# Forward pass of transformer blocks with sparse attention, retention and gated feed-forward

A Trainium2 kernel in Tile, and a series of changes to it. Each change is traced through the code, then its result is given.

The kernel runs transformer blocks over 512 tokens and 1024 features, keeping most product operands as pairs of a rounded high part and a remainder; `mm3` multiplies such pairs with three Tensor engine products. Weights arrive through `Stream`, which loads units in the order of `SPEC`, and `get` asserts that each name matches. SBUF tiles come from one pool, with a slot count per tag in `BUFS` and one slot for each `const` tile, and PSUM tiles use the tags `mm`, `s`, `t` and `o`, eight banks in all. Scalar and Vector engines empty PSUM, GpSimd takes some elementwise work, and Tile places the semaphores and slot waits. `weave` traces a side generator such as `nsa` or `retention` first and then queues projection work behind chosen products of it.

## The inputs

The reference program's inputs, by name, type and shape:

~~~text
x: float32 [1, 512, 1024]
norm_mix_w: float32 [1, 1024]
w_in: float32 [1, 1024, 6424]
cmp_pe_k: float32 [1, 32, 64]
cmp_w1_k: float32 [1, 2048, 256]
cmp_w2_k: float32 [1, 256, 64]
cmp_pe_v: float32 [1, 32, 64]
cmp_w1_v: float32 [1, 2048, 256]
cmp_w2_v: float32 [1, 256, 64]
w_nsa_branch: float32 [1, 512, 1024]
ret_gn_w: float32 [1, 4, 256]
w_ret_branch: float32 [1, 1024, 1024]
w_mix_out: float32 [1, 1024, 1024]
norm_ffn_w: float32 [1, 1024]
w_ffn_up: float32 [1, 1024, 5632]
ffn_conv_w: float32 [1, 3, 5632]
ffn_conv_b: float32 [1, 5632]
w_ffn_down: float32 [1, 2816, 1024]
norm_final_w: float32 [1024]
p_2: float32 [2, 1, 512, 256]
norm_mix_g_2: float32 [2, 1024]
w_in_2: float32 [2, 1024, 6656]
pool_w_2: float32 [2, 4, 128, 128]
pool_scale_2: float32 [2, 512]
conv_w_2: float32 [2, 3, 512]
q_norm_g_2: float32 [2, 64]
k_norm_g_2: float32 [2, 64]
lam_q1_2: float32 [2, 64]
lam_k1_2: float32 [2, 64]
lam_q2_2: float32 [2, 64]
lam_k2_2: float32 [2, 64]
sub_norm_g_2: float32 [2, 128]
w_pool_out_2: float32 [2, 512, 1024]
w_conv_out_2: float32 [2, 512, 1024]
w_attn_out_2: float32 [2, 512, 1024]
w_o_2: float32 [2, 1024, 1024]
norm_mlp_g_2: float32 [2, 1024]
w_up_2: float32 [2, 1024, 4096]
w_down_2: float32 [2, 4096, 1024]
norm_ple_g_2: float32 [2, 1024]
w_ple_gate_2: float32 [2, 1024, 1024]
w_ple_proj_2: float32 [2, 256, 1024]
~~~

## The kernel

This version passes the check below. Parts that the changes do not touch are left out, as marked.

~~~python
import math
from contextlib import ExitStack
import numpy as np
import concourse.bass as bass
import concourse.tile as tile
from concourse import mybir
from concourse.masks import make_identity
from concourse._compat import with_exitstack
F32 = mybir.dt.float32
F32R = mybir.dt.float32r
AF = mybir.ActivationFunctionType
ALU = mybir.AluOpType
AX = mybir.AxisListType
S = 512
D = 1024
EPS = 1e-6
NEG = -1e30
FFN_TILES = 22
FFN_GROUPS = (8, 8, 6)
N_CMP = 31
VEC = {}
def _vec_layout():
    n = 0
    def put(name, cols):
        nonlocal n
        VEC[name] = n
        n += cols
# ... lines 28 to 44 left out
    return n
N_VEC = _vec_layout()
IN_Q, IN_KV, IN_GATE = 0, 512, 1280
IN_RQ, IN_RK, IN_RV, IN_RG, IN_GM = 1304, 1816, 2328, 3352, 4376
def _spec():
    out = []
    def fm(name, w, r0, nk, c0):
        out.append((name, nk * 128, ("fm", w, r0, nk, [c0])))
    def tm(name, w, cols):
        c = sum(n for _, n in cols)
        k0 = 0
        for nk in (4, 4) if c <= 256 else (3, 3, 2):
            out.append((name, nk * c, ("tm", w, k0 * 128, nk, cols)))
            k0 += nk
    def kv(j):
        return (IN_KV + 128 * j, 128)
    tm("C", "w_in", [kv(0), kv(1)])
    tm("A", "w_in", [kv(2), kv(4), (IN_GATE, 24)])
    tm("B", "w_in", [kv(3), kv(5)])
    for c, t in enumerate("kv"):
        for u in range(4):
            out.append((f"w1{t}", 1024, ("tm", "cmp_w1_" + t, u * 512, 4, [(0, 256)])))
        tm(f"q{c}", "w_in", [(64 * h, 64) for j in (2 * c, 2 * c + 1) for h in (j, j + 4)])
    for h in range(4):
        fm(f"rq{h}", "w_in", 0, 8, IN_RQ + 128 * h)
        fm(f"rk{h}", "w_in", 0, 8, IN_RK + 128 * h)
        tm(f"rv{h}", "w_in", [(IN_RV + 256 * h, 256)])
        tm(f"rg{h}", "w_in", [(IN_RG + 256 * h, 256)])
    for f in range(8):
        fm(f"ga{f}", "w_in", 0, 8, IN_GM + 128 * f)
        fm(f"gb{f}", "w_in", 0, 8, IN_GM + 1024 + 128 * f)
        fm(f"ret{f}", "w_ret_branch", 0, 8, 128 * f)
        if f % 2 == 0:
            out.append((f"nsa{f}", 1024, ("fm", "w_nsa_branch", 0, 4, [128 * f, 128 * f + 128])))
    for f in range(8):
        fm(f"mix{f}", "w_mix_out", 0, 8, 128 * f)
    j0 = 0
    for gi, n in enumerate(FFN_GROUPS):
        for j in range(j0, j0 + n):
            fm(f"ug{j}", "w_ffn_up", 0, 8, 128 * j)
            fm(f"uv{j}", "w_ffn_up", 0, 8, 128 * (FFN_TILES + j))
        for f in range(8):
            fm(f"dn{gi}_{f}", "w_ffn_down", 128 * j0, n, 128 * f)
        j0 += n
    for i in range(2):
        w = ("w_in_2", i)
        for c in range(2):
            tm(f"k{i}_{c}", w, [(2560 + 256 * c, 256)])
            tm(f"q{i}_{c}", w, [(2048 + 256 * c, 256)])
            tm(f"v{i}_{c}", w, [(3072 + 256 * c, 256)])
            if c == 0:
                for g in range(4):
                    fm(f"a{i}_{g}", w, 0, 8, 128 * g)
            for g in (0,) if c == 0 else (1, 2, 3):
                fm(f"cx{i}_{g}", w, 0, 8, 512 + 128 * g)
                fm(f"cc{i}_{g}", w, 0, 8, 1536 + 128 * g)
# ... lines 101 to 119 left out
SPEC = _spec()
def _lay_out(inputs):
    def arr(w):
        if isinstance(w, tuple):
            return inputs[w[0]][w[1]]
        return inputs[w][0]
    def rows(a, r0, nk):
        return a[r0 : r0 + 128 * nk].reshape(nk, 128, a.shape[1])
# ... lines 128 to 130 left out
    for _, n, (kind, w, r0, nk, cols) in SPEC:
# ... lines 132 to 142 left out
        elif kind == "two":
            o = 0
            for x in w:
                a = rows(arr(x), 0, 4)
                dst[:, o : o + 512] = a[:, :, cols[0] : cols[0] + 128].transpose(1, 0, 2).reshape(128, 512)
                o += 512
        else:
            a = rows(arr(w), r0, nk)
            c = n // nk
# ... lines 152 to 159 left out
    def put(name, a):
        a = np.asarray(a).reshape(-1, 128).T
        v[:, VEC[name] : VEC[name] + a.shape[1]] = a
# ... lines 163 to 180 left out
def _constants():
# ... lines 182 to 194 left out
    def table(half, theta):
        inv = np.power(f(theta), -np.arange(half, dtype=f) / f(half)).astype(f)
        ang = (t[:, None] * inv[None, :]).astype(f)
        return np.cos(ang).astype(f), np.sin(ang).astype(f)
    co, si = table(8, 500000.0)
    c["k_rope"] = np.stack([co, si]).reshape(2, 4, 128, 8).transpose(2, 0, 1, 3).copy()
    co, si = table(64, 10000.0)
    c["k_rrope"] = np.stack([np.concatenate([co.T, co.T]), np.concatenate([-si.T, si.T])]).astype(f)
    dec = np.zeros((4, 128, 512), f)
    for h in range(4):
        lg = math.log1p(-(2.0 ** (-5.0 - h)))
        e = np.arange(512)[None, :] - p[:, None]
        dec[h] = np.where(e >= 0, np.exp(lg * np.maximum(e, 0)) * 128.0**-0.5, 0)
    c["k_decay"] = dec
    cnt = np.ones((128, 4, 16), f)
    for g, w in enumerate((2, 4, 8, 16)):
        cnt[:, g, :] = (w / np.minimum(np.arange(16) + 1, w))[None, :]
    c["k_cnt"] = cnt
    return c
BUFS = dict(
    KHL=8, VV=4, TK=6, QQ=2, TR=2, DD=2, RQ=8, RV=6, RG=4, OA=4, SU=2, PT=4,
    XH=8, XL=8, WR=3, WH=3, WL=3, rr=2, c4=24, cs=3,
)
OPT = dict(plan=[((0,), (0,), (0, 0.01)), ((4, 1), (1,), (0, 0.01)), ((5, 2), (2,), (0, 0.01)), ((6, 3), (3,), (0, 0.01)), ((7,), (), (0, 1))], **{"or": ("TK", "RQ", "KHL", "KHL")}, ps=dict(mm=2, s=2, t=3, o=1), w0=(0, 1), w1=(0, 0.01), w2=(0, 0.01), scale="VVVV", wlo=lambda name, u: False)
class Split:
    def __init__(self):
        self.h = []
        self.l = []
@with_exitstack
def tile_two_blocks(ctx: ExitStack, tc: tile.TileContext, a: dict, out: bass.AP, stop: str = ""):
    nc = tc.nc
    pool = ctx.enter_context(tc.tile_pool(name="pool", bufs=1))
    psum = ctx.enter_context(tc.tile_pool(name="psum", bufs=1, space=bass.MemoryType.PSUM))
    PS_BUFS = OPT["ps"]
    count = [0]
    def tl(tag, dt=F32, shape=(128, 512)):
        count[0] += 1
        return pool.tile(list(shape), dt, tag=tag, bufs=BUFS[tag], name=f"{tag}_{count[0]}")
    def const(name, shape, dt=F32):
        return pool.tile(list(shape), dt, tag=name, bufs=1, name=name)
    def ps(tag):
        count[0] += 1
        return psum.tile([128, 512], F32, tag=tag, bufs=PS_BUFS[tag], name=f"ps_{tag}_{count[0]}")
    def wide(tag, dt=F32):
        return tl(tag, dt, (128, 1280))
    class Halves:
        def __init__(self, tag, dt=F32):
            self.tag, self.dt, self.left = tag, dt, []
        def __call__(self):
            if not self.left:
                w = wide(self.tag, self.dt)
                self.left = [w[:, 0:512], w[:, 512:1024]]
            return self.left.pop(0)
    class Turns:
        def __init__(self, *tags):
            self.tags, self.n = tags, 0
        def __call__(self):
            self.n += 1
            return ps(self.tags[self.n % len(self.tags)])
    V, A, G = nc.vector, nc.scalar, nc.gpsimd
    class PE:
        last = None
        behind = None
        def _done(self, ins):
            if self.behind is not None:
                tc.add_manual_dep(
                    ins.ins, self.behind.name,
                    mybir.DependencyInfo(mybir.DependencyClass.NoSync, mybir.DependencyReason.DATA),
                    reason="order of the products",
                )
                self.behind = None
            self.last = ins.ins
        def matmul(self, *args, **kw):
            self._done(nc.tensor.matmul(*args, **kw))
        def transpose(self, *args, **kw):
            self._done(nc.tensor.transpose(*args, **kw))
    T = PE()
    def tt(eng, o, x, y, op):
        eng.tensor_tensor(o, x, y, op=op)
    def act(o, x, func=AF.Copy, **kw):
        A.activation(o, x, func, **kw)
    def stt(o, x, s, y, op0, op1, eng=None):
        (eng or V).scalar_tensor_tensor(o, x, s, y, op0=op0, op1=op1)
    def f32(x):
        return x.bitcast(F32)
    def split(hi, lo, src, col=None):
        if col is None:
            act(hi, src)
            tt(V, lo, src, f32(hi), ALU.subtract)
        else:
            act(hi, src, scale=col)
            stt(lo, src, col, f32(hi), ALU.mult, ALU.subtract)
    class Stream:
        def __init__(self):
            self.at = []
            o = 0
            for _, n, _ in SPEC:
                self.at.append(o)
                o += 128 * n
            self.raw = {}
            self.conv = {}
            self.n_dma = 0
            self.n_conv = 0
            self.n = 0
        def _dma(self, upto):
            while self.n_dma < min(upto, len(SPEC)):
                u = self.n_dma
                n = SPEC[u][1]
                r = tl("WR", F32, (128, 1024))
                w = a["w_all"]
                src = bass.AP(tensor=w.tensor, offset=w.offset + self.at[u], ap=[[n, 128], [1, n]])
                nc.sync.dma_start(r[:, :n], src)
                self.raw[u] = r
                self.n_dma += 1
        def _conv(self, upto):
            while self.n_conv < min(upto, len(SPEC)):
                u = self.n_conv
                self._dma(u + 1)
# ... lines 313 to 321 left out
        def get(self, name, n=1):
            i = self.n
            self._conv(i + 3)
            got = []
            for _ in range(n):
                assert SPEC[self.n][0] == name, (SPEC[self.n][0], name)
                got.append(self.conv.pop(self.n))
                self.n += 1
            return got if n > 1 else got[0]
    ws = Stream()
    def mm3(o, l, r, start, stop):
        T.matmul(o, l[0], r[0], start=start, stop=False)
        T.matmul(o, l[0], r[1], start=False, stop=False)
        T.matmul(o, l[1], r[0], start=False, stop=stop)
    def fm(o, unit, X, nk=8, off=0, start=True, stop=True, k0=0):
        for k in range(nk):
            c = slice((off + k) * 128, (off + k + 1) * 128)
            mm3(o, (unit[0][:, c], unit[1][:, c]), (X.h[k0 + k], X.l[k0 + k]), start and k == 0, stop and k == nk - 1)
    def tm(name, cols, X, evac, new=lambda: ps("mm")):
        ks = (4, 4) if cols <= 256 else (3, 3, 2)
        units = ws.get(name, len(ks))
        w = []
        for u, nk in zip(units, ks):
            wh, wl = (x[:, : nk * cols].rearrange("p (k c) -> p k c", k=nk) for x in u)
            w += [(wh[:, k, :], wl[:, k, :]) for k in range(nk)]
        for t in range(4):
            o = new()
            sl = slice(128 * t, 128 * t + 128)
            for k in range(8):
                mm3(o[:, :cols], (X.h[k][:, sl], X.l[k][:, sl]), w[k], k == 0, k == 7)
            evac(t, o)
# ... lines 353 to 364 left out
    def vcol(name, k=0):
        c = VEC[name] + k
        return vec[:, c : c + 1]
    X = Split()
    def x_tiles():
        return tl("XH", F32R), tl("XL", F32R)
    class Stats:
        def __init__(self, tmp="RV", n=8):
            self.n, self.i, self.acc, self.tmp = n, 0, None, tmp
        def add(self, x, col=None):
            kw = {} if col is None else {"scale": col}
            if self.acc is None:
                self.acc = tl("DD")
                act(self.acc, x, AF.Square, **kw)
            else:
                sq = tl(self.tmp)
                act(sq, x, AF.Square, **kw)
                tt(G if self.i < self.n - 2 else V, self.acc, self.acc, sq, ALU.add)
            self.i += 1
        def sums(self):
            o = ps("o")
            for t in range(4):
                T.matmul(o[:, 2 * t : 2 * t + 2], self.acc[:, 128 * t : 128 * t + 128], ones[:, 0:2], start=True, stop=True)
            return o[:, 0:8].rearrange("p (t two) -> p t two", two=2)[:, :, 0]
    def c4(n=16):
        return tl("c4", F32, (128, 16))[:, :n]
    def rsqrt_mean(sums, n, d):
        m = c4(n)
        V.tensor_scalar(m, sums, 1.0 / d, EPS, op0=ALU.mult, op1=ALU.add)
        r = c4(n)
        tt(G, r, m, nhalf[:, :n], ALU.pow)
        return r
    def row_of(r):
        dg = tl("RV")
        d3 = dg.rearrange("p (t c) -> p t c", t=4)
        tt(V, d3, ident[:, None, :].to_broadcast([128, 4, 128]), r[:, :, None].to_broadcast([128, 4, 128]), ALU.mult)
        o = ps("o")
        T.matmul(o, ones, dg, start=True, stop=True)
        row = tl("rr")
        act(row, o)
        return row
    xs = []
    st = Stats()
    nc.scalar.dma_start(vec, a["vec"])
    new_x = Halves("PT")
    for k in range(8):
        x = new_x()
        (nc.sync if k % 2 == 0 else nc.scalar).dma_start(x, a["xT"][k])
        xs.append(x)
        if k == 1:
# ... lines 415 to 427 left out
    for k in range(8):
# ... lines 429 to 432 left out
        st.add(xs[k])
    r1 = rsqrt_mean(st.sums(), 4, D)
    r1h = c4(4)
    V.tensor_scalar(r1h, r1, 0.5, None, op0=ALU.mult)
    r1row = row_of(r1)
    tt(V, cosr, cosr, r1row, ALU.mult)
    tt(V, sinr, sinr, r1row, ALU.mult)
    def token_pairs():
        return [tl("TK").rearrange("p (t c) -> p t c", t=2) for _ in range(2)]
    def evac_scaled(dst, r):
        def f(t, o):
            act(dst[t // 2][:, t % 2, :], o[:, :256], scale=r[:, t : t + 1])
        return f
    tokc = token_pairs()
    early = Turns("mm", "s", "mm", "s", "s")
    tm("C", 256, X, evac_scaled(tokc, r1), early)
    toka = token_pairs()
    gates = const("gates", (128, 4, 24))
    ev = evac_scaled(toka, r1)
    def evac_a(t, o):
        ev(t, o)
        act(gates[:, t, :], o[:, 256:280], AF.Tanh, scale=r1h[:, t : t + 1])
    tm("A", 280, X, evac_a, early)
    V.tensor_scalar(gates, gates, 0.5, 0.5, op0=ALU.mult, op1=ALU.add)
    def do_rope(tok):
        for half in range(2):
            v4 = tok[half].rearrange("p t (h c) -> p t h c", c=64)
            x1, x2 = v4[:, :, :, 0:8], v4[:, :, :, 8:16]
            tmp = tl("RV")[:, :256].rearrange("p (a t h c) -> p a t h c", a=4, t=2, h=4)
            shape = [128, 2, 4, 8]
            co = rope[:, 0, 2 * half : 2 * half + 2, None, :].to_broadcast(shape)
            si = rope[:, 1, 2 * half : 2 * half + 2, None, :].to_broadcast(shape)
            tt(V, tmp[:, 0], x1, co, ALU.mult)
            tt(V, tmp[:, 1], x2, si, ALU.mult)
            tt(V, tmp[:, 2], x1, si, ALU.mult)
            tt(V, tmp[:, 3], x2, co, ALU.mult)
            tt(V, x1, tmp[:, 0], tmp[:, 1], ALU.subtract)
            tt(V, x2, tmp[:, 2], tmp[:, 3], ALU.add)
    def transposed(tok, c0):
        o = ps("t")
        for t in range(4):
            T.transpose(o[:, 128 * t : 128 * t + 128], tok[t // 2][:, t % 2, c0 : c0 + 128], ident)
        return o
    VV = [tl("VV", F32R).rearrange("p (b c) -> p b c", b=4) for _ in range(4)]
    def evac_b(t, o):
        src = o[:, :256].rearrange("p (b c) -> p b c", b=4)
        col = r1[:, t : t + 1]
        act(VV[t][:, :, 0:64], src, scale=col)
        stt(VV[t][:, :, 64:128], src, col, f32(VV[t][:, :, 0:64]), ALU.mult, ALU.subtract)
    tm("B", 256, X, evac_b)
    kch = const("kch", (128, 2, 32), F32R)
    kcl = const("kcl", (128, 2, 32), F32R)
    vcs = const("vcs", (64, 2, 128), F32R)
    G.memset(f32(kch), 0.0)
    G.memset(f32(kcl), 0.0)
    BH = []
    for ti in range(2):
        o = transposed(tokc, 128 * ti)
        new_pt, new_su = Halves("PT"), Halves("SU")
        raw = [new_pt(), new_pt()]
        raw = [r[:, : 8 * 62].rearrange("p (j c) -> p j c", j=8) for r in raw]
        for g in range(2):
            t2 = new_su()
            b = 64 * g
            act(t2[0:64, :], o[b : b + 64, :])
            V.tensor_copy(t2[64:128, 0:511], o[b : b + 64, 1:512])
            view = t2.rearrange("p (c s) -> p s c", s=16)
            for half in range(2):
                tt(
                    G if half else V,
                    raw[half][:, :, 31 * g : 31 * g + 31],
                    view[:, 0:16:2, half : half + 31],
                    pe[:, ti, 8 * half : 8 * half + 8, None].to_broadcast([128, 8, 31]),
                    ALU.add,
                )
        bh = []
        for half in range(2):
            h = tl("RQ", F32R)[:, : 8 * 62].rearrange("p (j c) -> p j c", j=8)
            lo = tl("RQ", F32R)[:, : 8 * 62].rearrange("p (j c) -> p j c", j=8)
            split(h, lo, raw[half])
            bh.append((h, lo))
        BH.append(bh)
    tokq = []
    for ti in range(2):
        o = ps("s")
        for u in range(4):
            unit = ws.get("w1" + "kv"[ti])
            wh = unit[0][:, :1024].rearrange("p (k c) -> p k c", k=4)
            wl = unit[1][:, :1024].rearrange("p (k c) -> p k c", k=4)
            for kk in range(4):
                j = 4 * u + kk
                bh, bl = BH[ti][j // 8]
                mm3(o[:62, :256], (bh[:, j % 8, :], bl[:, j % 8, :]), (wh[:, kk, :], wl[:, kk, :]), j == 0, j == 15)
        hp = o[:62, :256]
        s1 = tl("RV")[:62, :256]
        act(s1, hp, AF.Square)
        V.tensor_scalar(s1, s1, 0.044715, 1.0, op0=ALU.mult, op1=ALU.add)
        tt(V, s1, s1, hp, ALU.mult)
        act(s1, s1, AF.Tanh, scale=math.sqrt(2.0 / math.pi))
        hg = tl("RV")[:62, :256]
        stt(hg, s1, 1.0, hp, ALU.add, ALU.mult)
        tq = token_pairs()
        tm(f"q{ti}", 256, X, evac_scaled(tq, r1))
        do_rope(tq)
        tokq.append(tq)
        o = ps("t")
        for i in range(2):
            T.transpose(o[:, 64 * i : 64 * i + 62], hg[:, 128 * i : 128 * i + 128], ident[:62, :62])
        oT = o[:, 0:128].rearrange("p (i c) -> p i c", i=2)
        if ti == 0:
            hT = tl("RV")[:, :124].rearrange("p (i c) -> p i c", i=2)
            act(hT, oT[:, :, :62], scale=0.5)
            o = ps("s")
            for i in range(2):
                T.matmul(o[:, :62], w2k[:, i, :], hT[:, i, :], start=i == 0, stop=i == 1)
            src = o[:, :62].rearrange("p (g c) -> p g c", g=2)
            split(kch[:, :, 0:31], kcl[:, :, 0:31], src)
        else:
            hT = tl("RV")[:, :128].rearrange("p (i g c) -> p i g c", i=2, g=2)
            G.memset(hT, 0.0)
            for i in range(2):
                act(hT[:, i, :, 0:31], oT[:, i, :62].rearrange("p (g c) -> p g c", g=2), scale=0.5)
            o = ps("s")
            for g in range(2):
                for i in range(2):
                    T.matmul(o[:32, 64 * g : 64 * g + 64], hT[:, i, g, :], w2v[:, i, :], start=i == 0, stop=i == 1)
                split(vcs[0:32, g, 0:64], vcs[0:32, g, 64:128], o[:32, 64 * g : 64 * g + 64])
                act(vcs[32:64, g, :], f32(vcs[0:32, g, :]))
    do_rope(toka)
    KH, KL = {}, []
    for b in range(2):
        o = transposed(toka, 128 * b)
        lo = tl("KHL", F32R)
        for g in range(2):
            h = tl("KHL", F32R)
            s0 = slice(64 * g, 64 * g + 64)
            s1 = slice(64 - 64 * g, 128 - 64 * g)
            act(h[s0], o[s0])
            act(h[s1], o[s0])
            tt(V, lo[s0], o[s0], f32(h[s0]), ALU.subtract)
            KH[b, g] = h
        KL.append(lo)
    OA = [tl("OA") for _ in range(4)]
    starts = (0, 128, 384, 768)
    def nsa(*pairs):
        for pair in pairs:
            o = transposed(tokq[pair // 2], 128 * (pair % 2))
            Q = []
            for g in range(2):
                q = tl("QQ", F32R)
                s0 = slice(64 * g, 64 * g + 64)
                s1 = slice(64 - 64 * g, 128 - 64 * g)
                act(q[s0], o[s0])
                tt(V, q[s1], o[s0], f32(q[s0]), ALU.subtract)
                Q.append((q, s0))
            yield
            for g in range(2):
                h = pair + 4 * g
                q, hs = Q[g]
                o = ps("s")
                sc3 = o[:, 0:128].rearrange("p (i c) -> p i c", i=4)
                for i in range(4):
                    qs = slice(128 * i, 128 * i + 128)
                    T.matmul(sc3[:, i, :], q[:, qs], kch[:, g, :], start=True, stop=False)
                    T.matmul(sc3[:, i, :], q[hs, qs], kcl[hs, g, :], start=False, stop=True)
                sc = tl("cs", F32, (128, 4, 32))
                G.memset(sc[:, :, 31:32], 0.0)
# ... lines 600 to 602 left out
                V.tensor_reduce(mx, scv, axis=AX.X, op=ALU.max)
                tt(V, scv, scv, mx[:, :, None].to_broadcast([128, 4, 31]), ALU.subtract)
                act(scv, scv, AF.Exp, scale=0.125)
                sm = c4(4)
                V.tensor_reduce(sm, scv, axis=AX.X, op=ALU.add)
# ... lines 608 to 611 left out
                def probs(b):
                    P = wide("SU")
                    nm, sm = c4(4), c4(4)
                    for i in range(4):
                        n = 128 * (i + 1)
                        o = ps("s")
                        qs = slice(128 * i, 128 * i + 128)
                        T.matmul(o[:, :n], q[:, qs], KH[b, g][:, :n], start=True, stop=False)
                        T.matmul(o[:, :n], q[hs, qs], KL[b][hs, :n], start=False, stop=True)
                        p = P[:, starts[i] : starts[i] + n]
                        V.tensor_tensor_reduce(
                            out=p, in0=o[:, :n], in1=mask[:, 512 - n :], scale=-0.125, scalar=3.0e38,
                            op0=ALU.add, op1=ALU.min, accum_out=nm[:, i : i + 1],
                        )
                        act(p, p, AF.Exp, scale=-1.0, bias=nm[:, i : i + 1], accum_out=sm[:, i : i + 1])
                    V.reciprocal(sm, sm)
                    tt(V, sm, sm, gates[:, :, 3 * h + 1 + b], ALU.mult)
                    for i in range(4):
                        p = P[:, starts[i] : starts[i] + 128 * (i + 1)]
                        e = OPT["scale"][i]
                        if e == "A":
                            act(p, p, scale=sm[:, i : i + 1])
                        else:
                            (V if e == "V" else G).tensor_scalar(p, p, sm[:, i : i + 1], None, op0=ALU.mult)
                    return P
                def flip(P):
                    ph, pl = wide("PT", F32R), wide("PT", F32R)
                    out = []
                    for kt in range(4):
                        n = 512 - 128 * kt
                        o = ps("t")
                        for i in range(kt, 4):
                            c = starts[i] + 128 * kt
                            T.transpose(o[:, 128 * (i - kt) : 128 * (i - kt) + 128], P[:, c : c + 128], ident)
                        c = starts[3 - kt]
                        split(ph[:, c : c + n], pl[:, c : c + n], o[:, :n])
                        out.append((ph[:, c : c + n], pl[:, c : c + n]))
                    return out
                P0 = probs(0)
                yield
                o = ps("t")
                for i in range(4):
                    T.transpose(o[0:32, 128 * i : 128 * i + 128], sc[:, i, :], ident)
                ch = tl("KHL", F32R)
                split(ch[0:32], ch[32:64], o[0:32])
                yield
                acc = ps("o")
                T.matmul(acc, vcs[:, g, :], ch[0:64], start=True, stop=False)
                for b in range(2):
                    P = P0 if b == 0 else probs(1)
                    yield
                    PT = flip(P)
                    yield
                    for kt in range(4):
                        vv = VV[kt][:, 2 * b + g, :]
                        c = slice(128 * kt, 512)
                        T.matmul(acc[:, c], vv, PT[kt][0], start=False, stop=False)
                        T.matmul(acc[:, c], vv, PT[kt][1], start=False, stop=b == 1 and kt == 3)
                    yield
                tmp = tl("KHL")
                act(tmp[0:64], acc[64:128])
                tt(V, OA[pair][64 * g : 64 * g + 64], acc[0:64], tmp[0:64], ALU.add)
                yield
    RQ = {}
    RV = {}
    RG = {}
    def ret_qk(name, h):
        def f():
            unit = ws.get(f"{name}{h}")
            o = ps("mm")
            fm(o, unit, X)
            t1 = tl("RG")
            sw = tl("RG")
            tt(V, t1, o, cosr, ALU.mult)
            act(sw[0:64], o[64:128])
            act(sw[64:128], o[0:64])
            tt(G, sw, sw, sinr, ALU.mult)
            tt(V, t1, t1, sw, ALU.add)
            hi, lo = tl("RQ", F32R), tl("RQ", F32R)
            split(hi, lo, t1)
            RQ[name, h] = (hi, lo)
        return f
    def ret_v(h):
        def f():
            vs = [(tl("RV", F32R).rearrange("p (t c) -> p t c", t=2), tl("RV", F32R).rearrange("p (t c) -> p t c", t=2)) for _ in range(2)]
            def evac(t, o):
                split(vs[t // 2][0][:, t % 2, :], vs[t // 2][1][:, t % 2, :], o[:, :256], r1[:, t : t + 1])
            tm(f"rv{h}", 256, X, evac)
            RV[h] = vs
        return f
    def ret_g(h):
        def f():
            gs = [tl("RG").rearrange("p (t c) -> p t c", t=2) for _ in range(2)]
            def evac(t, o):
                d = gs[t // 2][:, t % 2, :]
                act(d, o[:, :256], AF.Tanh, scale=r1h[:, t : t + 1])
                stt(d, d, 1.0, o[:, :256], ALU.add, ALU.mult)
            tm(f"rg{h}", 256, X, evac)
            RG[h] = gs
        return f
    OR = {}
    gnh = const("gnh", (128, 8))
    V.tensor_scalar(gnh, vec[:, VEC["gn_w"] : VEC["gn_w"] + 8], 0.5, None, op0=ALU.mult)
    def retention(h):
        dec = tl("DD")
        nc.gpsimd.dma_start(dec, a["k_decay"][h])
        q, k = RQ["rq", h], RQ["rk", h]
        PT = []
        raw, phw, plw = wide("SU"), wide("PT", F32R), wide("PT", F32R)
        for j in range(4):
            n = 512 - 128 * j
            c = starts[3 - j]
            js = slice(128 * j, 128 * j + 128)
            o = ps("s")
            mm3(o[:, :n], (k[0][:, js], k[1][:, js]), (q[0][:, 128 * j :], q[1][:, 128 * j :]), True, True)
            tt(V, raw[:, c : c + n], o[:, :n], dec[:, :n], ALU.mult)
            ph, pl = phw[:, c : c + n], plw[:, c : c + n]
            split(ph, pl, raw[:, c : c + n])
            PT.append((ph, pl))
            yield
        new_o = Halves("SU")
        os = [new_o().rearrange("p (t c) -> p t c", t=2) for _ in range(2)]
        mv = c4(8).rearrange("p (t c) -> p t c", t=4)
        for i in range(4):
            o = ps("t")
            for j in range(i + 1):
                sl = slice(128 * (i - j), 128 * (i - j) + 128)
                v = RV[h][j // 2]
                mm3(o[:, :256], (PT[j][0][:, sl], PT[j][1][:, sl]), (v[0][:, j % 2, :], v[1][:, j % 2, :]), j == 0, j == i)
            stats = c4(6)
            V.bn_stats(stats, o[:, :256])
            V.bn_aggr(mv[:, i, :], stats)
            stt(os[i // 2][:, i % 2, :], o[:, :256], mv[:, i, 0:1], RG[h][i // 2][:, i % 2, :], ALU.subtract, ALU.mult)
            yield
        m = c4(4)
        V.tensor_scalar(m, mv[:, :, 1], EPS, None, op0=ALU.add)
        rs = c4(4)
        tt(G, rs, m, nhalf[:, :4], ALU.pow)
        tt(V, rs, rs, r1, ALU.mult)
        for i in range(4):
            V.tensor_scalar(os[i // 2][:, i % 2, :], os[i // 2][:, i % 2, :], rs[:, i : i + 1], None, op0=ALU.mult)
        yield
        for half in range(2):
            o = ps("t")
            for i in range(4):
                T.transpose(o[:, 128 * i : 128 * i + 128], os[i // 2][:, i % 2, 128 * half : 128 * half + 128], ident)
            d = tl(OPT["or"][h])
            act(d, o, scale=gnh[:, 2 * h + half : 2 * h + half + 1])
            OR[2 * h + half] = d
        yield
    def weave(side, main, first=0, last=None):
        steps = []
        for _ in side:
            steps.append(T.last)
        main = list(main)
        lo = int(first * len(steps))
        hi = len(steps) if last is None else int(last * len(steps))
        for n, f in enumerate(main):
            at = min(len(steps) - 1, lo + n * (hi - lo) // len(main))
            T.behind = steps[at]
            f()
            T.behind = None
    def side(order):
        for x in order:
            parts = [nsa(y) if y < 4 else retention(y - 4) for y in (x if isinstance(x, tuple) else (x,))]
            while parts:
                for p in list(parts):
                    try:
                        next(p)
                        yield
                    except StopIteration:
                        parts.remove(p)
    def ret_in(*heads):
        return [f(*n) for h in heads for f, n in ((ret_qk, ("rq", h)), (ret_qk, ("rk", h)), (ret_v, (h,)), (ret_g, (h,)))]
    for order, heads, w in OPT["plan"]:
        weave(side(order), ret_in(*heads), *w)
    def split_all(src, new_h, new_l):
        s = Split()
        for x in src:
            h, lo = new_h(), new_l()
            split(h, lo, x)
            s.h.append(h)
            s.l.append(lo)
        return s
    def of(tag):
        return lambda: tl(tag, F32R)
    Oa = split_all(OA, of("RV"), of("VV"))
    Or = split_all([OR[k] for k in range(8)], of("RQ"), Halves("PT", F32R))
    xr = []
    M = Split()
    m_lo = ["TK"] * 6 + ["QQ"] * 2
    def gate(name, row, t):
        unit = ws.get(name)
        o = ps("mm")
        fm(o, unit, X)
        tt(V, t, o, row, ALU.mult)
        act(t, t, AF.Tanh, scale=0.5)
        return t
    nsa_unit = None
    for f in range(8):
        gs = Halves("SU")
        ga = gate(f"ga{f}", r1row, gs())
        gb = gate(f"gb{f}", r1row, gs())
# ... lines 815 to 817 left out
        if f % 2 == 0:
            nsa_unit = ws.get(f"nsa{f}")
        oa = ps("s")
        fm(oa, nsa_unit, Oa, nk=4, off=4 * (f % 2))
        stt(gb, gb, 1.0, ob, ALU.add, ALU.mult)
        stt(ga, ga, 1.0, oa, ALU.add, ALU.mult)
        tt(V, ga, ga, gb, ALU.add)
        h, lo = tl("KHL", F32R), tl(m_lo[f], F32R)
        split(h, lo, ga)
        M.h.append(h)
        M.l.append(lo)
    for k in range(8):
        x = tl("RG" if k < 4 else "OA")
        nc.sync.dma_start(x, a["xT"][k])
        xr.append(x)
    X2 = Split()
    st = Stats()
    main = Turns("mm", "s", "mm", "s", "s")
    for f in range(8):
        unit = ws.get(f"mix{f}")
        o = main()
        fm(o, unit, M)
        stt(xr[f], o, 0.5, xr[f], ALU.mult, ALU.add)
        h, lo = x_tiles()
        split(h, lo, xr[f], vcol("g_ffn", f))
# ... lines 843 to 845 left out
    X = X2
# ... lines 847 to 852 left out
    for gi, n in enumerate(FFN_GROUPS):
        H = Split()
        for j in range(j0, j0 + n):
            ys = []
            new_u, new_y = Halves("PT"), Halves("SU")
            for side, name in ((0, "ug"), (1, "uv")):
                unit = ws.get(f"{name}{j}")
                o = main()
# ... lines 861 to 864 left out
                tt(V, u, o, r2row, ALU.mult)
                c = side * FFN_TILES + j
                y = new_y()
                act(y, u, AF.Identity, scale=vcol("cw2", c), bias=vcol("cb", c))
                stt(y[:, 1:], u[:, :511], vcol("cw1", c), y[:, 1:], ALU.mult, ALU.add)
                stt(y[:, 2:], u[:, :510], vcol("cw0", c), y[:, 2:], ALU.mult, ALU.add)
                if side == 0:
                    act(y, y, AF.Silu)
                ys.append(y)
            tt(G, ys[1], ys[0], ys[1], ALU.mult)
            h, lo = tl("RQ", F32R), tl("KHL", F32R)
            split(h, lo, ys[1])
            H.h.append(h)
# ... lines 878 to 891 left out
    X = X2
# ... lines 893 to 907 left out
    for i in range(2):
        def norm_rows(i=i):
            if i == 0:
# ... lines 911 to 916 left out
                R = c4(4)
                tt(V, R, r3, r4, ALU.mult)
                return R, row_of(R), row_of(r3)
            R = rsqrt_mean(st5.sums(), 4, D)
# ... lines 921 to 931 left out
            def f():
                if kind == "v":
                    tag = ("QQ", "TR")[c]
                    tok = [tl(tag).rearrange("p (t c) -> p t c", t=2) for _ in range(2)]
                    tm(f"v{i}_{c}", 256, X, evac_scaled(tok, R))
                    Tv[c] = tok
                    return
                tok = token_pairs()
                tm(f"{kind}{i}_{c}", 256, X, evac_scaled(tok, R))
                ss = c4(16).rearrange("p (t g) -> p t g", t=4)
                for half in range(2):
                    sq = tl("RV")
                    s3 = sq.rearrange("p (t c) -> p t c", t=2)
                    tt(G, s3, tok[half], tok[half], ALU.mult)
                    V.tensor_reduce(ss[:, 2 * half : 2 * half + 2, :], sq.rearrange("p (t g c) -> p t g c", t=2, g=4), axis=AX.X, op=ALU.add)
                r = rsqrt_mean(ss.rearrange("p t g -> p (t g)"), 16, 64).rearrange("p (t g) -> p t g", t=4)
                if kind == "k":
                    for half in range(2):
                        v4 = tok[half].rearrange("p t (g c) -> p t g c", g=4)
                        tt(V, v4, v4, r[:, 2 * half : 2 * half + 2, :, None].to_broadcast([128, 2, 4, 64]), ALU.mult)
                    Tk[c] = tok
                else:
                    r8 = c4(16).rearrange("p (t g) -> p t g", t=4)
                    n8 = c4(16).rearrange("p (t g) -> p t g", t=4)
                    V.tensor_scalar(r8, r, 0.125, None, op0=ALU.mult)
                    V.tensor_scalar(n8, r, -0.125, None, op0=ALU.mult)
                    Tq[c] = tok
                    rq[c] = (r8, n8)
# ... lines 960 to 963 left out
        QK = {}
        def flip_qk(c, kq=kq):
            for hl in range(2):
                o = transposed(Tk[c], 128 * hl)
                kh, kl = tl("RQ", F32R), tl("RQ", F32R)
                split(kh, kl, o, kq)
                o = transposed(Tq[c], 128 * hl)
                qh, ql = tl("RQ", F32R), tl("RQ", F32R)
                split(qh, ql, o)
                QK[2 * c + hl] = (qh, ql, kh, kl)
        def attention(hd, i=i, sg=sg):
            c, hl = hd // 2, hd % 2
            qh, ql, kh, kl = QK[hd]
            E = (wide("SU"), wide("PT"))
# ... lines 978 to 998 left out
            AT = []
# ... lines 1000 to 1041 left out
            def f():
                unit = ws.get(f"a{i}_{g}")
                o = ps("mm")
                fm(o, unit, X)
                x = tl("RV")
                tt(V, x, o, Rrow, ALU.mult)
                cur, d = x, 1
                for _ in range(g + 1):
                    nxt = tl("RV")
                    G.tensor_copy(nxt[:, :d], cur[:, :d])
                    tt(G, nxt[:, d:], cur[:, d:], cur[:, : 512 - d], ALU.add)
                    cur, d = nxt, 2 * d
                tt(V, cur[:, :16], cur[:, :16], cnt[:, g, :], ALU.mult)
                stt(cur, cur, 1.0 / d, x, ALU.mult, ALU.subtract)
                hi, lo = tl("RV", F32R), tl("RV", F32R)
                split(hi, lo, cur)
                pd[g] = (hi, lo)
            return f
        pd = {}
        def pool_out(g, i=i):
            def f():
                o = ps("mm")
                c = slice(128 * g, 128 * g + 128)
                mm3(o, (pw[0][:, c], pw[1][:, c]), pd[g], True, True)
                y = tl("VV")
                act(y, o, scale=vcol(f"pool_scale{i}", g))
                Ya[g] = y
            return f
        def conv_in(g, i=i, Rrow=Rrow):
            cur = {}
            def cx():
                unit = ws.get(f"cx{i}_{g}")
                o = ps("mm")
                fm(o, unit, X)
                cur["x"] = tl("RV")
                tt(V, cur["x"], o, Rrow, ALU.mult)
            def cc():
                unit = ws.get(f"cc{i}_{g}")
                o = ps("mm")
                fm(o, unit, X)
                z = tl("RV")
                tt(V, z, o, Rrow, ALU.mult)
                tt(G, z, z, cur["x"], ALU.mult)
                y = tl("RV")
                act(y, z, scale=vcol(f"conv{i}2", g))
                stt(y[:, 1:], z[:, :511], vcol(f"conv{i}1", g), y[:, 1:], ALU.mult, ALU.add)
                stt(y[:, 2:], z[:, :510], vcol(f"conv{i}0", g), y[:, 2:], ALU.mult, ALU.add)
                cur["y"] = y
            def cb():
                unit = ws.get(f"cb{i}_{g}")
                o = ps("mm")
                fm(o, unit, X)
                b = tl("TK")
                tt(V, b, o, Rrow, ALU.mult)
                tt(G, b, b, cur["y"], ALU.mult)
                Yb[g] = b
# ... lines 1098 to 1102 left out
        for c in range(2):
            for kind in "kqv":
                tokens(kind, c)()
            flip_qk(c)
            def heads(c=c):
                yield from attention(2 * c)
                yield from attention(2 * c + 1)
# ... lines 1110 to 1112 left out
        M = Split()
# ... lines 1114 to 1148 left out
        X = X2
# ... lines 1150 to 1161 left out
        for gi in range(4):
            H = Split()
# ... lines 1164 to 1200 left out
        X = X2
# ... lines 1202 to 1231 left out
        X = X2
# ... lines 1233 to 1250 left out
def build(arr, num=None):
    import concourse.bacc as bacc
    nc = bacc.Bacc("TRN2", target_bir_lowering=False, num_devices=1)
    aps = {n: nc.dram_tensor(f"in_{n}", v.shape, F32, kind="ExternalInput").ap() for n, v in arr.items()}
    out = nc.dram_tensor("out_yT", (8, 128, S), F32, kind="ExternalOutput").ap()
    with tile.TileContext(nc, schedule_with_timeline_sim=True) as tc:
        tile_two_blocks(tc, aps, out)
    return nc
def kernel(**inputs):
    from concourse.bass_utils import run_bass_kernel_spmd
    arr = _arrays(inputs)
    nc = build(arr)
    r = run_bass_kernel_spmd(nc, [{f"in_{n}": v for n, v in arr.items()}], core_ids=[0])
    y = r.results[0]["out_yT"].reshape(D, S)
    return np.ascontiguousarray(y.T).reshape(1, S, D)
~~~

## The check

Each version is built for the chip and then run in the instruction-level simulator with its race detector on. The run must end, and the outputs must be finite and agree with the reference within bounds. A version can fail by a data race (a PSUM bank conflict among them), a semaphore race, a deadlock, NaN or inf, wrong values, a read of memory that it has not written, or a refusal by the build. The simulator fills memory that was never written with NaN and refuses most reads of bytes that still belong to an earlier tile. Tile gives a tile its slot at its first write; tiles of one tag take their slots in the order in which the code first writes them, while other ready work may be reordered; a deadlock over slots is found when the kernel is built.

## Change 1, to the kernel above

~~~diff
--- before.py
+++ after.py
@@ -60,16 +60,19 @@
         return (IN_KV + 128 * j, 128)
     tm("C", "w_in", [kv(0), kv(1)])
     tm("A", "w_in", [kv(2), kv(4), (IN_GATE, 24)])
-    tm("B", "w_in", [kv(3), kv(5)])
-    for c, t in enumerate("kv"):
+    for t in "kv":
         for u in range(4):
             out.append((f"w1{t}", 1024, ("tm", "cmp_w1_" + t, u * 512, 4, [(0, 256)])))
+    tm("B", "w_in", [kv(3), kv(5)])
+    for c in range(2):
         tm(f"q{c}", "w_in", [(64 * h, 64) for j in (2 * c, 2 * c + 1) for h in (j, j + 4)])
-    for h in range(4):
-        fm(f"rq{h}", "w_in", 0, 8, IN_RQ + 128 * h)
-        fm(f"rk{h}", "w_in", 0, 8, IN_RK + 128 * h)
-        tm(f"rv{h}", "w_in", [(IN_RV + 256 * h, 256)])
-        tm(f"rg{h}", "w_in", [(IN_RG + 256 * h, 256)])
+    for pair in range(2):
+        for h in (2 * pair, 2 * pair + 1):
+            fm(f"rq{h}", "w_in", 0, 8, IN_RQ + 128 * h)
+            fm(f"rk{h}", "w_in", 0, 8, IN_RK + 128 * h)
+        for h in (2 * pair, 2 * pair + 1):
+            tm(f"rv{h}", "w_in", [(IN_RV + 256 * h, 256)])
+            tm(f"rg{h}", "w_in", [(IN_RG + 256 * h, 256)])
     for f in range(8):
         fm(f"ga{f}", "w_in", 0, 8, IN_GM + 128 * f)
         fm(f"gb{f}", "w_in", 0, 8, IN_GM + 1024 + 128 * f)
@@ -473,22 +476,14 @@
         for t in range(4):
             T.transpose(o[:, 128 * t : 128 * t + 128], tok[t // 2][:, t % 2, c0 : c0 + 128], ident)
         return o
-    VV = [tl("VV", F32R).rearrange("p (b c) -> p b c", b=4) for _ in range(4)]
-    def evac_b(t, o):
-        src = o[:, :256].rearrange("p (b c) -> p b c", b=4)
-        col = r1[:, t : t + 1]
-        act(VV[t][:, :, 0:64], src, scale=col)
-        stt(VV[t][:, :, 64:128], src, col, f32(VV[t][:, :, 0:64]), ALU.mult, ALU.subtract)
-    tm("B", 256, X, evac_b)
     kch = const("kch", (128, 2, 32), F32R)
     kcl = const("kcl", (128, 2, 32), F32R)
     vcs = const("vcs", (64, 2, 128), F32R)
     G.memset(f32(kch), 0.0)
     G.memset(f32(kcl), 0.0)
-    BH = []
     for ti in range(2):
         o = transposed(tokc, 128 * ti)
-        new_pt, new_su = Halves("PT"), Halves("SU")
+        new_pt, new_ph, new_su = Halves("PT"), Halves("PT", F32R), Halves("SU")
         raw = [new_pt(), new_pt()]
         raw = [r[:, : 8 * 62].rearrange("p (j c) -> p j c", j=8) for r in raw]
         for g in range(2):
@@ -505,15 +500,13 @@
                     pe[:, ti, 8 * half : 8 * half + 8, None].to_broadcast([128, 8, 31]),
                     ALU.add,
                 )
-        bh = []
+        bh, bl = [], []
         for half in range(2):
-            h = tl("RQ", F32R)[:, : 8 * 62].rearrange("p (j c) -> p j c", j=8)
-            lo = tl("RQ", F32R)[:, : 8 * 62].rearrange("p (j c) -> p j c", j=8)
+            h = new_ph()[:, : 8 * 62].rearrange("p (j c) -> p j c", j=8)
+            lo = new_ph()[:, : 8 * 62].rearrange("p (j c) -> p j c", j=8)
             split(h, lo, raw[half])
-            bh.append((h, lo))
-        BH.append(bh)
-    tokq = []
-    for ti in range(2):
+            bh.append(h)
+            bl.append(lo)
         o = ps("s")
         for u in range(4):
             unit = ws.get("w1" + "kv"[ti])
@@ -521,8 +514,7 @@
             wl = unit[1][:, :1024].rearrange("p (k c) -> p k c", k=4)
             for kk in range(4):
                 j = 4 * u + kk
-                bh, bl = BH[ti][j // 8]
-                mm3(o[:62, :256], (bh[:, j % 8, :], bl[:, j % 8, :]), (wh[:, kk, :], wl[:, kk, :]), j == 0, j == 15)
+                mm3(o[:62, :256], (bh[j // 8][:, j % 8, :], bl[j // 8][:, j % 8, :]), (wh[:, kk, :], wl[:, kk, :]), j == 0, j == 15)
         hp = o[:62, :256]
         s1 = tl("RV")[:62, :256]
         act(s1, hp, AF.Square)
@@ -531,10 +523,6 @@
         act(s1, s1, AF.Tanh, scale=math.sqrt(2.0 / math.pi))
         hg = tl("RV")[:62, :256]
         stt(hg, s1, 1.0, hp, ALU.add, ALU.mult)
-        tq = token_pairs()
-        tm(f"q{ti}", 256, X, evac_scaled(tq, r1))
-        do_rope(tq)
-        tokq.append(tq)
         o = ps("t")
         for i in range(2):
             T.transpose(o[:, 64 * i : 64 * i + 62], hg[:, 128 * i : 128 * i + 128], ident[:62, :62])
@@ -572,10 +560,23 @@
             tt(V, lo[s0], o[s0], f32(h[s0]), ALU.subtract)
             KH[b, g] = h
         KL.append(lo)
+    VV = [tl("VV", F32R).rearrange("p (b c) -> p b c", b=4) for _ in range(4)]
+    def evac_b(t, o):
+        src = o[:, :256].rearrange("p (b c) -> p b c", b=4)
+        col = r1[:, t : t + 1]
+        act(VV[t][:, :, 0:64], src, scale=col)
+        stt(VV[t][:, :, 64:128], src, col, f32(VV[t][:, :, 0:64]), ALU.mult, ALU.subtract)
+    tm("B", 256, X, evac_b)
+    tokq = []
+    for c in range(2):
+        tq = token_pairs()
+        tm(f"q{c}", 256, X, evac_scaled(tq, r1))
+        do_rope(tq)
+        tokq.append(tq)
     OA = [tl("OA") for _ in range(4)]
     starts = (0, 128, 384, 768)
-    def nsa(*pairs):
-        for pair in pairs:
+    def nsa():
+        for pair in range(4):
             o = transposed(tokq[pair // 2], 128 * (pair % 2))
             Q = []
             for g in range(2):
@@ -755,7 +756,7 @@
             o = ps("t")
             for i in range(4):
                 T.transpose(o[:, 128 * i : 128 * i + 128], os[i // 2][:, i % 2, 128 * half : 128 * half + 128], ident)
-            d = tl(OPT["or"][h])
+            d = tl("KHL")
             act(d, o, scale=gnh[:, 2 * h + half : 2 * h + half + 1])
             OR[2 * h + half] = d
         yield
@@ -771,20 +772,19 @@
             T.behind = steps[at]
             f()
             T.behind = None
-    def side(order):
-        for x in order:
-            parts = [nsa(y) if y < 4 else retention(y - 4) for y in (x if isinstance(x, tuple) else (x,))]
-            while parts:
-                for p in list(parts):
-                    try:
-                        next(p)
-                        yield
-                    except StopIteration:
-                        parts.remove(p)
-    def ret_in(*heads):
-        return [f(*n) for h in heads for f, n in ((ret_qk, ("rq", h)), (ret_qk, ("rk", h)), (ret_v, (h,)), (ret_g, (h,)))]
-    for order, heads, w in OPT["plan"]:
-        weave(side(order), ret_in(*heads), *w)
+    fill = []
+    for h in (0, 1):
+        fill += [ret_qk("rq", h), ret_qk("rk", h)]
+    for h in (0, 1):
+        fill += [ret_v(h), ret_g(h)]
+    weave(nsa(), fill, *OPT["w0"])
+    def rets(hs):
+        for h in hs:
+            yield from retention(h)
+    fill = [ret_qk(n, h) for h in (2, 3) for n in ("rq", "rk")] + [ret_v(2), ret_g(2), ret_v(3), ret_g(3)]
+    weave(rets((0, 1)), fill, *OPT["w1"])
+    for _ in rets((2, 3)):
+        pass
     def split_all(src, new_h, new_l):
         s = Split()
         for x in src:
~~~

The change reorders `SPEC`, runs the compression, `B`, `q` and retention work in a new order, and moves `bh`/`bl` to `PT` and every `OR` tile to `KHL`. Two things are to be checked: whether `retention(0)` can finish and free its `RV` slots while `ret_v(1)` waits within six, and whether every `ws.get` call meets its units in the order `SPEC` lists them.

`BUFS` gives `RV=6`. `ret_v(0)` takes four tiles and `ret_v(1)` four more: its `t` = 0 writes take slots five and six, and its `t` = 2 writes need two slots of `RV[0]`. The last readers of those are the `mm3` products of `retention(0)` at `i` = 3. `retention(0)` allocates from `DD`, `SU`, `PT`, `c4` and `KHL` and from banks `s` and `t`, while the stalled outputs of `ret_v(1)` hold only the two `mm` banks. Its gate `RG[0]` comes from `ret_g(0)`, which precedes `ret_v(1)` in `fill`. `nsa`, traced before it, uses no `RV` slot and no `mm` bank in the lines printed, so it ends and frees its `SU`, `PT` and `KHL` tiles; the eight `OR` tiles then fit the eight `KHL` slots. So `retention(0)` finishes and frees the slots. `ret_v(3)` waits on `retention(2)` alike, with `ret_g(2)` listed before it.

`SPEC` now lists `C` (2 units), `A` (3), four `w1k`, four `w1v`, `B` (2), `q0` (2) and `q1` (2). The kernel calls `tm("C"`, `tm("A"`, four gets per `ti`, `tm("B"` and then `q{c}`. `weave` calls its list in order: `rq0`, `rk0`, `rq1`, `rk1`, `rv0`, `rg0`, `rv1`, `rg1`, then the same for heads 2 and 3. The `pair` loop appends exactly this, so the assertion in `get` holds.

Verdict: it passes the check.

Result: the version passed the check.

## Change 2, on top of change 1

~~~diff
--- before.py
+++ after.py
@@ -218,7 +218,7 @@
     KHL=8, VV=4, TK=6, QQ=2, TR=2, DD=2, RQ=8, RV=6, RG=4, OA=4, SU=2, PT=4,
     XH=8, XL=8, WR=3, WH=3, WL=3, rr=2, c4=24, cs=3,
 )
-OPT = dict(plan=[((0,), (0,), (0, 0.01)), ((4, 1), (1,), (0, 0.01)), ((5, 2), (2,), (0, 0.01)), ((6, 3), (3,), (0, 0.01)), ((7,), (), (0, 1))], **{"or": ("TK", "RQ", "KHL", "KHL")}, ps=dict(mm=2, s=2, t=3, o=1), w0=(0, 1), w1=(0, 0.01), w2=(0, 0.01), scale="VVVV", wlo=lambda name, u: False)
+OPT = dict(ps=dict(mm=2, s=2, t=3, o=1), w0=(0, 1), w1=(0, 0.01), w2=(0, 0.01), scale="VVVV", wlo=lambda name, u: False)
 class Split:
     def __init__(self):
         self.h = []
@@ -228,7 +228,7 @@
     nc = tc.nc
     pool = ctx.enter_context(tc.tile_pool(name="pool", bufs=1))
     psum = ctx.enter_context(tc.tile_pool(name="psum", bufs=1, space=bass.MemoryType.PSUM))
-    PS_BUFS = OPT["ps"]
+    PS_BUFS = dict(mm=2, s=3, t=2, o=1)
     count = [0]
     def tl(tag, dt=F32, shape=(128, 512)):
         count[0] += 1
@@ -657,7 +657,8 @@
                 split(ch[0:32], ch[32:64], o[0:32])
                 yield
                 acc = ps("o")
-                T.matmul(acc, vcs[:, g, :], ch[0:64], start=True, stop=False)
+                T.matmul(acc, vcs[0:32, g, :], ch[0:32], start=True, stop=False)
+                T.matmul(acc, vcs[32:64, g, :], ch[32:64], start=False, stop=False)
                 for b in range(2):
                     P = P0 if b == 0 else probs(1)
                     yield
~~~

The change drops `plan` and `or` from `OPT`, fixes `PS_BUFS` at three `s` and two `t` banks, and splits the first product into `acc` into two 32-row products. Two things are to be checked: whether two `t` banks suffice for every holder of `ps("t")`, and whether the products from rows 0:32 and 32:64 never write the bank of `acc` at the same time.

`PS_BUFS = dict(mm=2, s=3, t=2, o=1)` takes 2 + 3 + 2 + 1 = 8 banks, all that PSUM has. Each printed holder of `ps("t")`, such as `transposed`, each `kt` of `flip` and each `i` of `retention`, fills one bank and hands it to Scalar or Vector readers that need no second `t` bank. A third holder waits only for those readers, so two banks suffice.

`vcs[0:32, g, :]` and `ch[0:32]` start at partition 0; `vcs[32:64, g, :]` and `ch[32:64]` start at partition 32. The products are therefore 32-row tiles in different row groups, and both write 128 partitions by 512 columns of `acc`, the only `o` bank. The second waits for the Vector subtraction in `split` that writes `ch[32:64]`, and that subtraction does not wait for the first product. The Trainium skill, page "PSUM — Partial Sum Buffer", leaves it to software to keep different row tiles out of one bank at once. No wait stands between these two, so their writes to `acc` race.

Verdict: it fails with a data race.

Result: the version failed with a data race.

~~~text
PsumBankConflict: PSUM bank conflict (core 0): PE WRITE(ps_o_189_1175) and the earlier PE WRITE(ps_o_189_1175) both use PSUM bank 0, partitions 0-31, and nothing orders them: the earlier instruction is PE instruction #665 and engine PE is only synchronized with PE instructions through #661. PSUM collision: two Tensor Engine matmuls from different row tiles (stationary operands at SBUF partitions 0 and 32, tiling mode 32x128) write the same PSUM bank quadrant (partitions 0-127 and 0-127) without ordering. The PE array runs different row tiles of one tiling mode concurrently; on trn2 this is NRT error 1004 (PSUM_COLLISION) at 4 or more fp32 columns per matmul and silently wrong sums at 1-2 columns. Order the two with a semaphore wait, or put them on different banks. (neuron-cc's scheduler fences such pairs, in a pass concourse does not run; Tile serializes the accesses to each PSUM bank.)
[cut]
~~~

## Change 3, to the kernel above

~~~diff
--- before.py
+++ after.py
@@ -656,7 +656,8 @@
                 split(ch[0:32], ch[32:64], o[0:32])
                 yield
                 acc = ps("o")
-                T.matmul(acc, vcs[:, g, :], ch[0:64], start=True, stop=False)
+                T.matmul(acc, vcs[0:32, g, :], ch[0:32], start=True, stop=False)
+                T.matmul(acc, vcs[32:64, g, :], ch[32:64], start=False, stop=False)
                 for b in range(2):
                     P = P0 if b == 0 else probs(1)
                     yield
~~~

The change replaces the 64-row product of `vcs` and `ch` that opens `acc` with two 32-row products, on rows 0:32 and 32:64. Two things are to be checked: whether the second product adds to the first in `acc` under its `start` and `stop` flags, and whether the two products, on different row groups of the array, never write that PSUM bank at the same time.

The first product carries `start=True` and writes all 512 columns of `acc` on 128 partitions, which clears the bank's written bits and sets them again. The second carries `start=False` and names the same elements, so its flags ask for an addition, and `stop=False` on both leaves the group open for the `PT` products. Rows 0:32 and 32:64 together are the 64 rows of the former product. The flags are right.

The stationary operands start at partitions 0 and 32 with 32 rows each, so the products sit in different row groups. The Trainium skill, page "TensorE: Matmul & The Clock Gate", states that such products run concurrently, starting about 4 ns apart, while 512 columns at 2.4 GHz stream for about 213 ns. The first waits for the Scalar write of `ch[0:32]`, the second for the Vector write of `ch[32:64]`; neither wait covers the first product's end. Queue order alone separates them, so both can write the bank of `acc` at once, which is a data race.

Verdict: it fails with a data race.

Result: the version failed with a data race.

~~~text
PsumBankConflict: PSUM bank conflict (core 0): PE WRITE(ps_o_193_1179) and the earlier PE WRITE(ps_o_193_1179) both use PSUM bank 0, partitions 0-31, and nothing orders them: the earlier instruction is PE instruction #658 and engine PE is only synchronized with PE instructions through #653. PSUM collision: two Tensor Engine matmuls from different row tiles (stationary operands at SBUF partitions 0 and 32, tiling mode 32x128) write the same PSUM bank quadrant (partitions 0-127 and 0-127) without ordering. The PE array runs different row tiles of one tiling mode concurrently; on trn2 this is NRT error 1004 (PSUM_COLLISION) at 4 or more fp32 columns per matmul and silently wrong sums at 1-2 columns. Order the two with a semaphore wait, or put them on different banks. (neuron-cc's scheduler fences such pairs, in a pass concourse does not run; Tile serializes the accesses to each PSUM bank.)
[cut]
~~~

## Change 4, on top of change 1

This one passes the check and is taken as given; later changes start from it.

~~~diff
--- before.py
+++ after.py
@@ -218,7 +218,7 @@
     KHL=8, VV=4, TK=6, QQ=2, TR=2, DD=2, RQ=8, RV=6, RG=4, OA=4, SU=2, PT=4,
     XH=8, XL=8, WR=3, WH=3, WL=3, rr=2, c4=24, cs=3,
 )
-OPT = dict(plan=[((0,), (0,), (0, 0.01)), ((4, 1), (1,), (0, 0.01)), ((5, 2), (2,), (0, 0.01)), ((6, 3), (3,), (0, 0.01)), ((7,), (), (0, 1))], **{"or": ("TK", "RQ", "KHL", "KHL")}, ps=dict(mm=2, s=2, t=3, o=1), w0=(0, 1), w1=(0, 0.01), w2=(0, 0.01), scale="VVVV", wlo=lambda name, u: False)
+OPT = dict(ps=dict(mm=2, s=2, t=3, o=1), w0=(0, 1), w1=(0, 0.01), w2=(0, 0.01), scale="VVVV", wlo=lambda name, u: False)
 class Split:
     def __init__(self):
         self.h = []
~~~

## Change 5, on top of change 4

~~~diff
--- before.py
+++ after.py
@@ -657,7 +657,8 @@
                 split(ch[0:32], ch[32:64], o[0:32])
                 yield
                 acc = ps("o")
-                T.matmul(acc, vcs[:, g, :], ch[0:64], start=True, stop=False)
+                T.matmul(acc, vcs[0:32, g, :], ch[0:32], start=True, stop=False)
+                T.matmul(acc, vcs[32:64, g, :], ch[32:64], start=False, stop=False)
                 for b in range(2):
                     P = P0 if b == 0 else probs(1)
                     yield
~~~

The change splits the opening product of `acc` in `nsa` into one over rows 0:32 of `vcs` and `ch` and one over rows 32:64. Two things are to be checked: whether the two products, which occupy different row groups of the array, are kept from writing the bank of `acc` together, and whether their accumulated sum equals the former 64-row product.

`acc = ps("o")` is one bank, and both new products write its 128 partitions and 512 columns, from row groups at partitions 0 and 32. Their inputs become ready separately: `split(ch[0:32], ch[32:64], o[0:32])` writes `ch[0:32]` with `act` on the Scalar engine and `ch[32:64]` with `tt(V, ...)`, which reads `ch[0:32]` and not `acc`. `_done` adds an edge only while `behind` is set; `weave` sets it around `f()`, after the loop `for _ in side`, and the edge is `NoSync`. Only queue order is left. The Trainium skill, page "PSUM — Partial Sum Buffer", counts two unordered writes from different row tiles of one tiling mode into one bank and quadrant as a collision on trn2. The second product can write `acc` while the first is still writing it.

Each element of the former product summed 64 terms over the rows of `vcs` and `ch`. The new pair covers rows 0 to 31 with `start=True` and rows 32 to 63 with `start=False`, the same 64 terms. That sum is defined only if the writes are ordered, and they race.

Verdict: it fails with a data race.

Result: the version failed with a data race.

~~~text
PsumBankConflict: PSUM bank conflict (core 0): PE WRITE(ps_o_189_1175) and the earlier PE WRITE(ps_o_189_1175) both use PSUM bank 0, partitions 0-31, and nothing orders them: the earlier instruction is PE instruction #662 and engine PE is only synchronized with PE instructions through #659. PSUM collision: two Tensor Engine matmuls from different row tiles (stationary operands at SBUF partitions 0 and 32, tiling mode 32x128) write the same PSUM bank quadrant (partitions 0-127 and 0-127) without ordering. The PE array runs different row tiles of one tiling mode concurrently; on trn2 this is NRT error 1004 (PSUM_COLLISION) at 4 or more fp32 columns per matmul and silently wrong sums at 1-2 columns. Order the two with a semaphore wait, or put them on different banks. (neuron-cc's scheduler fences such pairs, in a pass concourse does not run; Tile serializes the accesses to each PSUM bank.)
[cut]
~~~
